# A change to a kernel

A Trainium2 kernel in raw Bass. Each change is traced through the code before it is run; then its result is given, and at the end why.

## The inputs

From the reference program:

~~~python
D_MODEL = 1024
BATCH = 1
SEQ = 512
DEPTH = 2
DEC_BATCH = 8
DEC_SEQ = 1
PAST_LEN = 2048
PAGE_SIZE = 128
N_EVEN = (DEPTH + 1) // 2
N_ODD = DEPTH // 2
D_FF = ((8 * D_MODEL // 3 + 127) // 128) * 128
RMS_EPS = 1e-6
ROPE_THETA = 10000.0
CHUNK = 128
Q_BLOCK = 128
RET_HEADS = 4
RET_DK = D_MODEL // 8
RET_DV = D_MODEL // 4
SSM_HEADS = 16
SSM_HEAD_DIM = 64
SSM_D_INNER = SSM_HEADS * SSM_HEAD_DIM
SSM_STATE = 64
SSM_GROUPS = 2
CONV_W = 4
CONV_DIM = SSM_D_INNER + 2 * SSM_GROUPS * SSM_STATE
HYB_IN = 2 * RET_HEADS * RET_DK + 2 * RET_HEADS * RET_DV + SSM_D_INNER + CONV_DIM + SSM_HEADS
HYB_MIX = RET_HEADS * RET_DV + SSM_D_INNER
MLA_HEADS = 16
Q_LORA = 512
KV_LORA = 256
QK_NOPE = 64
QK_ROPE = 32
V_DIM = 64
MLA_IN = Q_LORA + KV_LORA + QK_ROPE
MLA_SCALE = (QK_NOPE + QK_ROPE) ** -0.5
kernel_name = 'hybrid_retention_ssd_mla_macaron_step'
~~~

The reference program's inputs, by name, type and shape:

~~~text
x_prompt: float32 [1, 512, 1024]
x_sample: float32 [8, 1, 1024]
state_ret: float32 [1, 8, 4, 128, 256]
state_ssm: float32 [1, 8, 16, 64, 64]
state_conv: float32 [1, 8, 3, 1280]
cache_ckv: float32 [1, 160, 128, 256]
cache_krope: float32 [1, 160, 128, 32]
page_table: int32 [8, 16]
norm_ffn1: float32 [2, 1024]
ffn1_w_in: float32 [2, 1024, 5632]
ffn1_w_out: float32 [2, 2816, 1024]
norm_mix: float32 [2, 1024]
norm_ffn2: float32 [2, 1024]
ffn2_w_in: float32 [2, 1024, 5632]
ffn2_w_out: float32 [2, 2816, 1024]
hyb_w_in: float32 [1, 1024, 5392]
hyb_w_out: float32 [1, 2048, 1024]
hyb_conv_w: float32 [1, 4, 1280]
hyb_conv_b: float32 [1, 1280]
hyb_dt_bias: float32 [1, 16]
hyb_a_log: float32 [1, 16]
hyb_d_skip: float32 [1, 16]
hyb_norm_w: float32 [1, 1024]
mla_w_in: float32 [1, 1024, 800]
mla_q_norm_w: float32 [1, 512]
mla_kv_norm_w: float32 [1, 256]
mla_w_uq: float32 [1, 512, 1536]
mla_w_uk: float32 [1, 256, 16, 64]
mla_w_uv: float32 [1, 256, 16, 64]
mla_w_o: float32 [1, 1024, 1024]
final_norm_w: float32 [1024]
~~~

## The kernel

This version passes the check below. Parts that the changes do not touch are left out, as marked.

~~~python
import numpy as np
import concourse.bass as bass
from concourse import mybir
from contextlib import ExitStack
F32 = mybir.dt.float32
F32R = mybir.dt.float32r
I32 = mybir.dt.int32
ALU = mybir.AluOpType
ACT = mybir.ActivationFunctionType
AX = mybir.AxisListType
P = 128
D = 1024
KD = D // P
NP_ = 512
NS = 8
T = NP_ + NS
TH = T // 2
TQ = T // 4
NTT = NP_ // P
FF = 2816
KF = FF // P
EPS = 1e-6
# ... lines 23 to 26 left out
SH, SHD = 16, 64
CONV_W = 4
XBC = 10
MH, NOPE, ROPE, VD = 16, 64, 32, 64
QL, KVL = 512, 256
MLA_SCALE = (NOPE + ROPE) ** -0.5
NEG = -1e30
R = 4
CW = 4 * P
BLOB = 2 * KVL + ROPE
V_FFN1, V_MIX, V_FFN2 = (0, 24), (8, 32), (16, 40)
V_FINAL, V_CONVW, V_CONVB, V_DSKIP, V_HNORM, V_QNORM, V_KVNORM, V_DTB, V_ALOG, V_KEND = 48, 56, 96, 106, 114, 122, 126, 128, 144, 160
V_SEL = 176
V_COLS = 180
# ... lines 41 to 50 left out
    def step(self, name, chunks=0, unused=0):
# ... lines 52 to 94 left out
    for g, after in enumerate(("ssm xT0", "ssm xT1", "ssm prep")):
# ... lines 96 to 160 left out
def program(nc, io, phases=PHASES):
# ... lines 162 to 165 left out
    def at(name, shape, offset, dtype=F32):
        return nc.alloc_sbuf_tensor_at(name, shape, dtype, offset=offset)
# ... lines 168 to 171 left out
    XT, _ = sb("residual", [P, KD, T])
    XH, XH_OFF = sb("x_high", [P, KD, T], F32R)
    XL, XL_OFF = sb("x_low", [P, KD, T], F32R)
    WRAW, _ = sb("w_raw", [P, R, CW])
    WH, WH_OFF = sb("w_high", [P, R, CW], F32R)
    WL, _ = sb("w_low", [P, R, CW], F32R)
    RSTD, RSTD_OFF = sb("rstd", [P, T])
    SQS, SQS_OFF = sb("square_sums", [P, T])
    cursor[0] += 4 * T
    SQT, SQT_OFF = sb("squares", [P, 2, T])
# ... lines 182 to 185 left out
    PV, _ = sb("vectors", [P, V_COLS])
    CON, _ = sb("constants", [P, 5, P])
    REGION = cursor[0]
    IDENT, ONES, UPTO, AFTER, NEGM = (CON[:, i, :] for i in range(5))
# ... lines 190 to 193 left out
    PS = nc.alloc_psum_tensor("psum", [P, 8, 512], F32)
    stack = ExitStack()
    sem = lambda name: stack.enter_context(nc.semaphore(name))
# ... lines 197 to 216 left out
    def bank0(step):
        return 4 * plan.set_of[step]
    def acc(step, banks=4):
        return PS[:, bank0(step):bank0(step) + banks, 0:TH]
    def halves(ap):
        return ap.rearrange("p (b t) -> p b t", b=2)
    def wait_full(eng, step, i=None):
        n = plan.turn_of[step] + 1
        eng.wait_ge(acc_full[plan.set_of[step]], n if i is None else n + i)
    def wait_free(eng, step, i=None):
        n = plan.turn_of[step] + 1
        eng.wait_ge(acc_free[plan.set_of[step]], n if i is None else n + i)
    def acquire(pe, step, i=None):
# ... lines 230 to 245 left out
        step, last, real = plan.chunks[n - R]
# ... lines 247 to 253 left out
    def split_high(act, n, i=None, used=0, split=0, per_slot=0):
# ... lines 255 to 258 left out
        nc.scalar.activation(WH[:, slot, :], WRAW[:, slot, :], ACT.Copy).then_inc(w_high, 1)
# ... lines 260 to 264 left out
    def gemm(pe, step, mtiles, ktiles, rhs, i=None, split=0, before_k=None, cols=TH):
# ... lines 266 to 320 left out
    e.AFTER, e.GU, e.GU_OFF, e.IDENT, e.NEGM, e.ONES = AFTER, GU, GU_OFF, IDENT, NEGM, ONES
    e.PS, e.PV, e.REGION, e.RSTD, e.SQS_OFF, e.RSTD_OFF = PS, PV, REGION, RSTD, SQS_OFF, RSTD_OFF
    e.SQT_OFF, e.UPTO, e.VT_OFF, e.WH, e.WH_OFF, e.WL = SQT_OFF, UPTO, VT_OFF, WH, WH_OFF, WL
    e.XH, e.XH_OFF, e.XL, e.acc, e.acc_free = XH, XH_OFF, XL, acc, acc_free
    e.acc_full, e.acquire, e.at, e.bank0, e.first_wait = acc_full, acquire, at, bank0, first_wait
    e.gemm, e.halves, e.io, e.nc, e.nn_of = gemm, halves, io, nc, nn_of
    e.out_stored, e.pe_stats, e.phases, e.plan, e.sem = out_stored, pe_stats, phases, plan, sem
# ... lines 328 to 333 left out
    def _(sp):
# ... lines 335 to 355 left out
        for pair in range(1, 4):
            tiles = slice(2 * pair, 2 * pair + 2)
            sp.dma_start(XT[:, tiles, :], io["x"][:, tiles, :]).then_inc(x_loaded[pair], 16)
# ... lines 359 to 370 left out
    def _(pe):
        def ffn(f):
            nn = nn_of[f]
            gemm(pe, (f, "in", 0), 2, KD, x_rhs, before_k=first_wait(pe, nn))
# ... lines 375 to 381 left out
            for g in (0, 1):
                gemm(pe, (f, "out", g), 2, KF, h_rhs,
                     before_k=(lambda k: pe.wait_ge(hl_done, done - KF + k + 1)) if g == 0 else None)
# ... lines 385 to 401 left out
    def _(act):
        ahead = [0]
        def splits(k):
            for _ in range(k):
                split_high(act, ahead[0])
                ahead[0] += 1
# ... lines 408 to 423 left out
        def highs(nn, pair, tiles=range(2)):
            for m in tiles:
                t = 2 * pair + m
                nc.scalar.activation(XH[:, t, :], XT[:, t, :], ACT.Copy,
                                     scale=PV[:, norm_col[nn] + t:norm_col[nn] + t + 1]).then_inc(xh_done, 1)
        def roots(nn):
            act.wait_ge(rcp_done, nn + 1)
            nc.scalar.activation(VT[:, 2, :], VT[:, 1, :], ACT.Sqrt).then_inc(root_done, 1)
        def stats(step, nn):
# ... lines 433 to 435 left out
            nc.scalar.activation(RSTD[:].rearrange("p (q t) -> p q t", q=4), PS[:, b0:b0 + 4, TH:TH + TQ],
                                 ACT.Copy).then_inc(rstd_done, 1)
# ... lines 438 to 440 left out
        def hidden_high(f, g, i=None):
# ... lines 442 to 445 left out
            nc.scalar.activation(out, src, ACT.Copy).then_inc(hh_done, 1)
# ... lines 447 to 483 left out
        act.dma_start(PV[:], io["vectors"]).then_inc(v_loaded, 16)
# ... lines 485 to 499 left out
        env.splits, env.squares, env.highs, env.stats = splits, squares, highs, stats
# ... lines 501 to 509 left out
    def _(dve):
        ahead = [0]
        seq = [0]
        def splits(k):
            for _ in range(k):
                split_low(dve, ahead[0])
                ahead[0] += 1
        def link(ins):
            seq[0] += 1
            ins.then_inc(dve_seq, 1)
            dve.wait_ge(dve_seq, seq[0])
        def lows(nn, pair, tiles=range(2)):
# ... lines 522 to 528 left out
        def stats(step, nn):
            dve.wait_ge(stats_full, nn + 1)
            link(nc.vector.tensor_scalar(VT[:, 0, :], PS[:, bank0(step), TH:TH + TQ], 1.0 / D, EPS, ALU.mult, ALU.add))
            nc.vector.reciprocal(VT[:, 1, :], VT[:, 0, :]).then_inc(rcp_done, 1)
# ... lines 533 to 560 left out
        def residual(step, pair, scale):
            wait_full(dve, step)
            if step == (phases[-1], "out", 3):
# ... lines 564 to 568 left out
                dve.sem_inc(last_done, 1)
                return
            x = XT[:, 2 * pair:2 * pair + 2, :].rearrange("p m (b t) -> p (m b) t", b=2)
            nc.vector.scalar_tensor_tensor(x, acc(step), scale, x, ALU.mult,
                                           ALU.add).then_inc(acc_free[plan.set_of[step]], 1)
# ... lines 574 to 620 left out
        env.splits, env.lows, env.stats, env.residual, env.link, env.seq = splits, lows, stats, residual, link, seq
# ... lines 622 to 635 left out
    def _(pool):
        pool.dma_start(CON[:], io["constants"]).then_inc(c_loaded, 16)
        halves_added = [0]
        def norm_sums(nn):
            for pair in range(4):
# ... lines 641 to 644 left out
                if pair == 0:
                    nc.gpsimd.tensor_tensor(SQS[:], SQT[:, 0, :], SQT[:, 1, :], ALU.add).then_inc(squares_added, 1)
                else:
                    pool.wait_ge(squares_added, q - 4)
                    nc.gpsimd.tensor_tensor(SQS[:], SQS[:], SQT[:, 0, :], ALU.add).then_inc(sum_half, 1)
                    halves_added[0] += 1
                    pool.wait_ge(sum_half, halves_added[0])
                    nc.gpsimd.tensor_tensor(SQS[:], SQS[:], SQT[:, 1, :], ALU.add).then_inc(squares_added, 1)
# ... lines 653 to 676 left out
def lay_out(q, phases=PHASES):
# ... lines 678 to 680 left out
    for ph in phases:
        if ph in FFNS:
            l, which = int(ph[1]), {"a": 1, "b": 2}[ph[0]]
# ... lines 684 to 690 left out
        else:
# ... lines 692 to 694 left out
            uq = a["mla_w_uq"][0].reshape(QL, MH, NOPE + ROPE)
            uq = np.concatenate([uq, uq[:, :, 80:], uq[:, :, 64:80]], 2).reshape(QL, MH * P)
            uv = a["mla_w_uv"][0].reshape(2, P, 2, CW).transpose(2, 0, 1, 3).reshape(-1, P, CW)
# ... lines 698 to 728 left out
def hyb_parts(e):
    nc, io, plan, at, sem, PS = e.nc, e.io, e.plan, e.at, e.sem, e.PS
    REGION, ZONE = e.REGION, e.RSTD_OFF
    IDENT, ONES, UPTO, AFTER, PV, RSTD = e.IDENT, e.ONES, e.UPTO, e.AFTER, e.PV, e.RSTD
    acc, bank0, halves = e.acc, e.bank0, e.halves
    wait_full, wait_free, acquire = e.wait_full, e.wait_free, e.acquire
    full = lambda step: e.acc_full[plan.set_of[step]]
    free = lambda step: e.acc_free[plan.set_of[step]]
    nn = e.nn_of["hyb"]
    before = e.phases[nn - 1] if nn else None
# ... lines 739 to 791 left out
    DECB = at("ssm_sample_decay", [P, 64], ZONE + 9632)
# ... lines 793 to 801 left out
    SSS = at("ssm_sample_state", [P, 4, 512], ZONE + 12480)
# ... lines 803 to 818 left out
    sss_loaded, sss_stored = sem("ssm_state_loaded"), sem("ssm_state_stored")
# ... lines 820 to 831 left out
    def pe(pe):
        def transposes(step, items, waits=()):
# ... lines 834 to 988 left out
        hin(16, before_k=e.first_wait(pe, nn))
        e.pe_stats(pe, ("hin", 16), nn)
        hin(21, before_k=e.spread_at(pe, 6, ("hin", 16), nn))
# ... lines 992 to 1001 left out
        hin(18, before_k=dt_turns)
        hin(19, before_k=lambda k: pe.wait_ge(dtt_read, 1) if k == 0 else None)
# ... lines 1004 to 1099 left out
        hin(11, before_k=ret_sample_norm)
# ... lines 1101 to 1113 left out
    def act(act, a):
        def conv_group(g):
# ... lines 1116 to 1124 left out
            nc.scalar.activation(CSO[:, c0:c0 + 2, 2, :], CR[:, own, 515:523], ACT.Copy).then_inc(tails_done, 1)
# ... lines 1126 to 1131 left out
        def read_qk(g):
# ... lines 1133 to 1138 left out
            ins.then_inc(free(step), 1)
        def masked_logs(c):
            if c:
                wait_full(act, ("ssm D", c - 1))
            for h in range(SH):
                ins = nc.scalar.activation(LM[:, h, :], AFTER, ACT.Copy, scale=LA[:, c, h:h + 1])
# ... lines 1145 to 1154 left out
        conv_group(18)
        nc.scalar.activation(DA[:, 0, :], PV[:, V_ALOG:V_ALOG + SH], ACT.Exp)
        act.wait_ge(dt_abs, 1)
# ... lines 1158 to 1166 stand in the diff
        nc.scalar.activation(BC[:, :, NP_:T], SCV[:, 8:10, :], ACT.Silu).then_inc(convs_done, 1)
        for g in range(3):
            a.splits(2)
# ... lines 1170 to 1173 left out
        step = "ssm prep"
        wait_full(act, step)
        b = bank0(step)
        nc.scalar.activation(BTOK[:].rearrange("p c n -> p (c n)"), PS[:, b, :], ACT.Copy)
        nc.scalar.activation(BH8[:], PS[0:NS, b + 3, 0:P], ACT.Copy)
        nc.scalar.activation(DECB[:], PS[:, b + 3, 256:320], ACT.Copy)
        nc.scalar.activation(DEX[:].rearrange("p a b -> p (a b)"), PS[:, b + 3, 128:256], ACT.Exp).then_inc(bh_done, 1)
        act.wait_ge(xd_done, 1)
        nc.scalar.activation(XH8[:], XDS[:], ACT.Copy).then_inc(xh8_done, 1)
# ... lines 1183 to 1188 left out
        for c in range(NTT):
# ... lines 1190 to 1197 left out
            for g in range(2):
                nc.scalar.activation(EM[:, 8 * g:8 * g + 8, :].rearrange("p h i -> p (h i)"),
                                     PS[:, b + 2 * g:b + 2 * g + 2, :].rearrange("p a b -> p (a b)"),
                                     ACT.Exp).then_inc(free(step) if g else em_done, 1)
# ... lines 1202 to 1205 left out
            if c % 2:
                step = ("ssm ys", c // 2)
                wait_full(act, step)
                nc.scalar.activation(YB[:, c // 2, :], PS[:, bank0(step), :], ACT.Copy).then_inc(free(step), 1)
        step = "ret sT"
        wait_full(act, step)
        b = bank0(step)
        nc.scalar.activation(KV8[:], PS[0:NS, b:b + 3, :], ACT.Copy).then_inc(free(step), 1)
        wait_free(act, step)
        def v_tokens(h):
# ... lines 1216 to 1218 left out
            nc.scalar.activation(VTOK[:].rearrange("p j (m e) -> p m j e", m=2),
                                 PS[:, b + 1:b + 3, :].rearrange("p m (j e) -> p m j e", j=NTT), ACT.Copy).then_inc(free(step), 1)
# ... lines 1221 to 1229 left out
        def sample_rows_out(r):
# ... lines 1231 to 1237 left out
            ins.then_inc(free(step), 1)
        v_tokens(0)
        nc.scalar.activation(KH8[:], KV8[:, 0, :], ACT.Copy)
        nc.scalar.activation(VH8[:], KV8[:, 1:3, :].rearrange("p a b -> p (a b)"), ACT.Copy).then_inc(rs_high, 1)
        for h in range(RH):
# ... lines 1243 to 1249 left out
            nc.scalar.activation(RST[:, h, :], PS[:, b + 2, 0:RDV], ACT.Copy).then_inc(free(step), 1)
# ... lines 1251 to 1263 left out
        nc.scalar.activation(RV[:], RV[:], ACT.Sqrt).then_inc(rr_done, 1)
# ... lines 1265 to 1269 left out
        nc.scalar.activation(SV[:], SV[:], ACT.Sqrt).then_inc(sr_done, 1)
# ... lines 1271 to 1273 left out
        for t in range(8):
# ... lines 1275 to 1277 left out
            nc.scalar.activation(YH[:, t, :], XS[:, t, :], ACT.Copy,
                                 scale=PV[:, V_HNORM + t:V_HNORM + t + 1]).then_inc(yh_done, 1)
        act.wait_ge(rvs_done, 1)
        nc.scalar.activation(RVS[:], RVS[:], ACT.Sqrt).then_inc(rrs_done, 1)
# ... lines 1282 to 1284 left out
        for t in range(6):
# ... lines 1286 to 1288 left out
            nc.scalar.activation(XH[:, t, 0:NP_], OB[:, t, 0:NP_], ACT.Copy).then_inc(mh_done, 1)
# ... lines 1290 to 1292 left out
        nc.scalar.activation(XH[:, :, NP_:T], OB[:, :, NP_:T], ACT.Copy).then_inc(osh_done, 1)
        for t in range(6, 8):
            act.wait_ge(og_done, 2)
            nc.scalar.activation(XH[:, t, 0:NP_], OB[:, t, 0:NP_], ACT.Copy).then_inc(mh_done, 1)
# ... lines 1297 to 1308 left out
    def dve(dve, a):
        link = a.link
        def rstd_pair(step, out):
# ... lines 1312 to 1314 left out
            ins.then_inc(free(step), 1)
        def conv_read(g):
# ... lines 1317 to 1323 left out
            ins.then_inc(free(step), 1)
            wait_free(dve, step)
        def conv_tile(g, m):
            c = 2 * (g - 16) + m
            cr = CR[:, 2 * (g % 2) + m, :]
            w = [PV[:, V_CONVW + XBC * k + c:V_CONVW + XBC * k + c + 1] for k in range(CONV_W)]
            dve.wait_ge(tap_done, c + 1)
            for k in range(1, CONV_W):
                ins = nc.vector.scalar_tensor_tensor(CACC[:, m, 0:NP_], cr[:, k:k + NP_], w[k], CACC[:, m, 0:NP_], ALU.mult, ALU.add)
# ... lines 1333 to 1336 left out
        def conv_samples():
            taps = PV[:, V_CONVW:V_CONVW + 4 * XBC].rearrange("p (k c) -> p c k", k=4).unsqueeze(3)
            dve.wait_ge(tails_done, 5)
            nc.vector.tensor_tensor(TAP0[:], SCI[:, :, 0, :], taps[:, :, 0, :].broadcast_to([P, XBC, NS]), ALU.mult)
            link(nc.vector.tensor_tensor(TAPS[:], CSO[:], taps[:, :, 1:4, :].broadcast_to([P, XBC, 3, NS]), ALU.mult))
# ... lines 1342 to 1350 stand in the diff
                src = RAW[:, g % 2, m, :]
                stt = lambda out, i0, i1: nc.vector.scalar_tensor_tensor(out, i0, scale, i1, ALU.mult, ALU.mult)
                if t >= 2:
                    dve.wait_ge(rot_done, t - 1)
                stt(dst, src, CT[:])
                stt(ROT[0:64, m, :], src[64:128], SN[64:128, :])
                link(stt(ROT[64:128, m, :], src[0:64], SN[0:64, :]))
                nc.vector.tensor_tensor(dst, dst, ROT[:, m, :], ALU.add).then_inc(rot_done, 1)
        def x_tokens(v):
# ... lines 1360 to 1367 left out
            ins.then_inc(free(step), 1)
# ... lines 1369 to 1377 left out
        step = ("hin", 21)
        wait_full(dve, step)
        nc.vector.tensor_tensor(halves(DTR[:]), PS[0:SH, bank0(step):bank0(step) + 2, 0:TH], halves(RSTD[0:SH, :]),
                                ALU.mult).then_inc(free(step), 1)
# ... lines 1382 to 1393 left out
        nc.vector.tensor_tensor(DX[0:NS, NTT, :], PS[0:NS, b, 64:80], bias[0:NS], ALU.add).then_inc(dtt_read, 1)
# ... lines 1395 to 1407 left out
        link(nc.vector.tensor_scalar(DS_[:], DE[:], 2.0, None, ALU.add))
        link(nc.vector.reciprocal(DS_[:], DS_[:]))
        link(nc.vector.tensor_tensor(DS_[:], DS_[:], DE[:], ALU.mult))
        link(nc.vector.tensor_tensor(DS2[:], DS_[:], DS_[:], ALU.mult))
# ... lines 1412 to 1425 stand in the diff
            a.splits(1)
        conv_samples()
# ... lines 1428 to 1430 left out
        for g in range(3):
            a.splits(2)
            rotate(g)
# ... lines 1434 to 1436 left out
        step = "ssm prep"
        wait_full(dve, step)
        b = bank0(step)
        nc.vector.tensor_tensor(XDS[:].rearrange("p (h d) -> p h d", d=SHD),
                                PS[0:NS, b + 1:b + 3, :].rearrange("p a (h d) -> p (a h) d", d=SHD),
                                DT[0:NS, NTT, :].unsqueeze(2).broadcast_to([NS, SH, SHD]), ALU.mult).then_inc(xd_done, 1)
        dve.wait_ge(bh_done, 1)
        nc.vector.tensor_tensor(BL8[:], PS[0:NS, b + 3, 0:P], BH8[:].bitcast(F32), ALU.subtract).then_inc(free(step), 1)
# ... lines 1445 to 1452 left out
        def chunk_scores(c):
# ... lines 1454 to 1458 left out
                dve.wait_ge(m_done, 2 * c)
            nc.vector.tensor_tensor(SM[:], PS[:, b:b + 2, 0:P], UPTO.unsqueeze(1).broadcast_to([P, 2, P]), ALU.mult)
# ... lines 1461 to 1469 stand in the diff
                a.splits(1)
                if g:
                    wait_free(dve, ("ssm D", c))
                else:
# ... lines 1474 to 1485 stand in the diff
            dve.wait_ge(kv_full, c + 1)
            if c == 0:
                nc.vector.tensor_copy(SST[:], PS[:, b + 2, :]).then_inc(sst_done, 1)
                dve.wait_ge(dskip_done, 1)
            else:
                for g in range(2):
                    rows = slice(64 * g, 64 * g + 64)
                    s = SST[rows, :].rearrange("p (h d) -> p h d", h=8)
                    ins = nc.vector.tensor_tensor(s, s, DEX[rows, 1, c * SH + 8 * g:c * SH + 8 * g + 8]
                                                  .unsqueeze(2).broadcast_to([64, 8, SHD]), ALU.mult)
                link(ins)
                nc.vector.tensor_tensor(SST[:], SST[:], PS[:, b + 2, :], ALU.add).then_inc(sst_done, 1)
            dve.wait_ge(sst_done, c + 1)
            wait_full(dve, step)
            for g in range(2):
                x = XS[:, 4 * g:4 * g + 4, tok]
                ins = nc.vector.tensor_tensor(x, x, PS[:, b + g, :].rearrange("p (t i) -> p t i", t=4), ALU.add)
# ... lines 1503 to 1508 stand in the diff
                nc.vector.tensor_tensor(SSS[:], SSS[:], PS[:, bank0(step):bank0(step) + 4, :], ALU.add).then_inc(free(step), 1)
                wait_free(dve, step)
            if c < NTT - 1:
                chunk_scores(c + 1)
        def ret_tokens(h):
            step = ("ret T", h)
            wait_full(dve, step)
            nc.vector.tensor_tensor(KTOK[:], PS[:, bank0(step), :].rearrange("p (j d) -> p j d", d=P),
                                    PV[:, V_KEND + 4 * h:V_KEND + 4 * h + 4].unsqueeze(2).broadcast_to([P, NTT, P]),
# ... lines 1518 to 1526 left out
            ins.then_inc(free(step), 1)
        def sample_state(p):
# ... lines 1529 to 1536 left out
            ins.then_inc(free(step), 1)
# ... lines 1538 to 1546 left out
        for i in range(4):
# ... lines 1548 to 1552 left out
            if i == 0:
# ... lines 1554 to 1560 left out
                ins.then_inc(free(step), 1)
# ... lines 1562 to 1575 left out
        def sample_columns():
# ... lines 1577 to 1582 left out
            ins.then_inc(free(step), 1)
# ... lines 1584 to 1588 left out
        step = "ret norm"
        wait_full(dve, step)
        nc.vector.tensor_scalar(RV[:], PS[:, bank0(step), :], 1.0 / RDV, EPS, ALU.mult, ALU.add).then_inc(free(step), 1)
# ... lines 1592 to 1594 left out
        nc.vector.reciprocal(RV[:], RV[:]).then_inc(rv_done, 1)
# ... lines 1596 to 1599 left out
        step = "ssm norm"
        wait_full(dve, step)
        nc.vector.tensor_scalar(SV[:], PS[:, bank0(step), 0:TH], 1.0 / 512, EPS, ALU.mult, ALU.add).then_inc(free(step), 1)
        a.splits(2)
        wait_free(dve, step)
        nc.vector.reciprocal(SV[:], SV[:]).then_inc(sv_done, 1)
        step = "ret spread"
# ... lines 1607 to 1611 left out
        ins.then_inc(free(step), 1)
# ... lines 1613 to 1618 left out
        step = "ssm spread"
# ... lines 1620 to 1627 left out
        dve.sem_inc(free(step), 1)
# ... lines 1629 to 1635 left out
        for t in range(8):
# ... lines 1637 to 1641 left out
            if t == 3:
# ... lines 1643 to 1645 left out
                nc.vector.reciprocal(RVS[:], RVS[:]).then_inc(rvs_done, 1)
# ... lines 1647 to 1658 left out
        nc.vector.tensor_tensor(o, o, RVS[:].unsqueeze(2).broadcast_to([P, RH, 2, NS]), ALU.mult).then_inc(os_done, 1)
# ... lines 1660 to 1679 left out
    def pool(pool, a):
# ... lines 1681 to 1687 left out
        def chunk_logs(c):
            if c:
                wait_full(pool, ("ssm sc", c - 1))
            nc.gpsimd.tensor_copy(LAW[:], LA[:, c, :].rearrange("p (g h) -> p h g", g=2).unsqueeze(3)
                                  .broadcast_to([P, 8, 2, 64])).then_inc(law_done, 1)
# ... lines 1693 to 1712 left out
        pool.dma_start(SSS[:], io["state_ssm"][:, 0:4]).then_inc(sss_loaded, 16)
# ... lines 1714 to 1724 left out
        pool.dma_start(io["ssm_s"][:, 0:4], SSS[:]).then_inc(sss_stored, 16)
# ... lines 1726 to 1729 left out
        pool.dma_start(SSS[:], io["state_ssm"][:, 4:8]).then_inc(sss_loaded, 16)
# ... lines 1731 to 1733 left out
        pool.dma_start(io["ssm_s"][:, 4:8], SSS[:]).then_inc(sss_stored, 16)
# ... lines 1735 to 1785 left out
def mla_parts(e):
    nc, io, plan, at, sem, PS = e.nc, e.io, e.plan, e.at, e.sem, e.PS
    REGION, GU_OFF, ZONE = e.REGION, e.GU_OFF, e.RSTD_OFF
    IDENT, NEGM, ONES, PV, RSTD = e.IDENT, e.NEGM, e.ONES, e.PV, e.RSTD
    acc, bank0, halves = e.acc, e.bank0, e.halves
    wait_full, wait_free, acquire = e.wait_full, e.wait_free, e.acquire
    full = lambda step: e.acc_full[plan.set_of[step]]
    free = lambda step: e.acc_free[plan.set_of[step]]
    nn = e.nn_of["mla"]
    before = e.phases[nn - 1] if nn else None
    XH, XL = e.XH, e.XL
    QF = at("queries", [P, (MH + 2) * T], REGION)
    Q = QF[:, 0:MH * T].rearrange("p (h t) -> p h t", h=MH)
    CKF = QF[:, MH * T:].rearrange("p (c t) -> p c t", c=2)
    QLW = at("sample_q_latent_rows", [P, 1024], ZONE + 5120)
    V = at("values", [P, NTT, MH * VD], REGION + 37440)
    TAB = at("query_scale", [P, T], REGION + 37440)
    TABR = at("rope_table", [P, T], REGION + 39520)
# ... lines 1804 to 1810 stand in the diff
    SCP = at("sample_probs", [P, 2 * PAGE], REGION + 58944)
    OLAT = at("sample_out_latent", [P, 2, MH, NS], REGION + 59968)
    CQF = at("q_latent", [P, 4, T], REGION + 62144)
# ... lines 1814 to 1817 left out
    PTS = at("sample_probs_by_key", [P, 2, P], REGION + 68288)
# ... lines 1819 to 1821 left out
    OS = [at("sample_out0", [P, KVL], REGION + 69312), at("sample_out1", [P, KVL], REGION + 60992)]
# ... lines 1823 to 1825 left out
    WUV = at("w_uv_f32", [P, 2, MH * VD], REGION + 70336)
    WUKT = at("w_uk_by_head", [NOPE, MH, KVL], e.XH_OFF)
    KTT = at("keys", [P, MH, NP_], e.XH_OFF)
# ... lines 1829 to 1835 stand in the diff
        small[0] += size
        return at(name, shape, small[0] - size)
    QT2 = little("sample_q_second", [P, MH, NS])
# ... lines 1839 to 1849 left out
    LC = little("sample_chunk_sum", [P, 2])
    LT = little("sample_sum", [P, 2])
# ... lines 1852 to 1857 stand in the diff
    mx_done, oh_done, ol_done = sem("row_max_done"), sem("out_high_done"), sem("out_low_done")
    ckb_done, init_full, init_free = sem("new_rows_by_head_done"), sem("sample_start_full"), sem("sample_start_read")
    qk_full, turn_full, pv_full = sem("sample_scores_full"), sem("sample_probs_turned"), sem("sample_values_full")
    init_ready = sem("sample_start_ready")
    nm_done, sp_done = sem("sample_less_max_done"), sem("sample_probs_done")
    pts_done, merged, os_done = sem("sample_probs_by_key_done"), sem("sample_out_merged"), sem("sample_out_normed")
    s_part, masks_done = sem("scores_block_full"), sem("masks_ready")
    S_ORDER = (3, 0, 2, 1)
    OT_TILES = [(0, 3), (3, 6), (6, 8)]
    block_of = lambda it, jt: it * (it + 1) // 2 + jt
# ... lines 1868 to 1873 stand in the diff
    def pe(pe):
        def transposes(step, items, waits=()):
# ... lines 1876 to 1882 left out
        e.gemm(pe, ("min", 0), 2, KD, e.x_rhs, before_k=e.first_wait(pe, nn))
        e.pe_stats(pe, ("min", 0), nn)
        e.gemm(pe, ("min", 1), 2, KD, e.x_rhs, before_k=e.spread_at(pe, 3, ("min", 0), nn))
        e.gemm(pe, ("min", 2), 2, KD, e.x_rhs)
        e.gemm(pe, ("min", 3), 1, KD, e.x_rhs)
        step = "mla cnorm"
# ... lines 1889 to 1909 stand in the diff
                mm = nc.tensor.matmul(PS[32 * j:32 * j + 32, b + hg // 2, (hg % 2) * KVL:(hg % 2 + 1) * KVL],
                                      QF[0:NOPE, q:q + 32], WUKT[:, h, :], start=True, stop=True)
# ... lines 1912 to 1916 left out
        def sample_start():
            wait_free(pe, ("uv", 0))
            wait_free(pe, ("uv", 1))
# ... lines 1920 to 1952 left out
        def sample_turns(c):
            pe.wait_ge(sp_done, c + 1)
            if c:
                pe.wait_ge(pts_done, c)
            for p in range(2):
                mm = nc.tensor.transpose(SA[:, (2 + p) * P:(3 + p) * P], SCP[:, p * P:(p + 1) * P], IDENT)
            mm.then_inc(turn_full, 1)
        def sample_values(c):
            blob = BLOBS[c % 3]
            pe.wait_ge(pts_done, c + 1)
# ... lines 1963 to 1968 left out
            mm.then_inc(pv_full, 1)
        for g in range(4):
            e.gemm(pe, ("uk", g), 2, 2, lambda k: (CKH[:, k, :], CKL[:, k, :]), cols=NP_ // 2,
                   before_k=(lambda k: pe.wait_ge(ck_done, k + 1)) if g == 0 else None)
        for g in range(2):
            step = ("uv", g)
# ... lines 1975 to 1985 left out
        def scores(h):
            step = ("att S", h)
# ... lines 1988 to 1994 stand in the diff
                n, (bank, col) = (it + 1) * P, s_place[it]
                nc.tensor.matmul(PS[:, b + bank, col:col + n], Q[:, h, it * P:n], KTT[:, h, 0:n], start=True, stop=False)
# ... lines 1997 to 2008 left out
        for h in range(MH + 1):
# ... lines 2010 to 2021 left out
            if h == 1:
                wait_free(pe, ("uv", 1))
# ... lines 2024 to 2044 left out
        step = "smp T"
# ... lines 2046 to 2053 left out
        step = "smp O"
# ... lines 2055 to 2063 left out
        def wo_first():
# ... lines 2065 to 2067 left out
            for half in range(2):
# ... lines 2069 to 2071 left out
                for k in range(KD):
                    n = plan.first[step] + k // 2
                    for m in range(2):
                        if not half and m == 0:
# ... lines 2076 to 2080 left out
                        for w, x, start, stop in ((wh, XH, k == 0, False), (wh, XL, False, False), (wl, XH, False, k == KD - 1)):
                            mm = nc.tensor.matmul(PS[:, b0 + 2 * m + half, 0:TH], w, x[:, k, cols], start=start, stop=stop)
                    if half and k % 2:
                        mm.then_inc(e.w_used if k < KD - 1 else full(step), 1)
        wo_first()
# ... lines 2086 to 2091 stand in the diff
                a.stats(("min", 0), nn)
            wait_free(act, ("min", g))
            nc.scalar.activation(SQC[:, 2 * g:2 * g + 2, :], CQF[:, 2 * g:2 * g + 2, :], ACT.Square).then_inc(lsq_done, 1)
            for m in range(2):
                t = 2 * g + m
                nc.scalar.activation(XQH[:, t, :], CQF[:, t, :], ACT.Copy,
                                     scale=PV[:, V_QNORM + t:V_QNORM + t + 1]).then_inc(xqh_done, 1)
            if g:
                a.splits(2)
        a.splits(2)
        wait_free(act, ("min", 2))
        nc.scalar.activation(SQC[:, 4:6, :], CKF[:], ACT.Square).then_inc(lsq_done, 1)
# ... lines 2104 to 2125 stand in the diff
            b = bank0(step)
# ... lines 2127 to 2133 stand in the diff
                wait_full(act, ("att TO", h - 2))
                wait_free(act, ("att TO", h - 2))
            b = bank0(step)
            for n, it in enumerate((3, 2, 0, 1)):
# ... lines 2138 to 2142 left out
            ins.then_inc(free(step), 1)
        def sample_exps(c):
            u = c % 2
            act.wait_ge(nm_done, c + 1)
            if c:
                act.wait_ge(turn_full, c)
# ... lines 2149 to 2154 left out
        def turned_high(v):
# ... lines 2156 to 2160 left out
            if v < 2:
                kept = Q[:, 2 * t0 + 1:2 * t1:2, 0:NP_]
                nc.scalar.activation(kept, src, ACT.Copy).then_inc(free(step), 1)
                wait_free(act, step)
                src = kept
            nc.scalar.activation(XH[:, t0:t1, 0:NP_], src, ACT.Copy).then_inc(oh_done, 1)
        exps(0)
        for h in range(MH + 1):
            if h + 1 < MH:
                exps(h + 1)
            else:
# ... lines 2172 to 2177 stand in the diff
        wait_free(act, "smp O")
        nc.scalar.activation(XH[:, :, NP_:T], OTS[:], ACT.Copy).then_inc(oh_done, 1)
        for g in range(4):
# ... lines 2181 to 2191 left out
    def dve(dve, a):
        link = a.link
        def latent(g, out):
# ... lines 2195 to 2197 left out
            nc.vector.tensor_tensor(halves(out[:, 1, :]), acc(step)[:, 2:4, :], halves(RSTD[:]),
                                    ALU.mult).then_inc(free(step), 1)
            wait_free(dve, step)
        def uq(g):
# ... lines 2202 to 2206 left out
            ins.then_inc(free(step), 1)
# ... lines 2208 to 2226 left out
        step = ("min", 3)
        wait_full(dve, step)
        nc.vector.tensor_tensor(halves(KRX[64:128, :]), PS[64:128, bank0(step):bank0(step) + 2, 0:TH],
                                halves(TABK[64:128, :]), ALU.mult).then_inc(free(step), 1)
        wait_free(dve, step)
        link(nc.vector.tensor_copy(KRB[64:96, :], KRX[96:128, :]))
        nc.vector.tensor_tensor(KRT[64:96, :], KRX[64:96, :], KRB[64:96, :], ALU.add).then_inc(kr_done, 1)
        dve.wait_ge(kr_done, 1)
        nc.vector.tensor_copy(KRT[96:128, :], KRT[64:96, :]).then_inc(kr_done, 1)
        link(nc.vector.memset(KRN[:], 0.0))
        nc.vector.tensor_copy(KRN[0:32, :], KRT[64:96, NP_:T])
        a.splits(2)
# ... lines 2239 to 2258 stand in the diff
        for g in range(2, 8):
            uq(g)
        wait_free(dve, ("uq", 7))
# ... lines 2262 to 2264 left out
        link(nc.vector.tensor_tensor(QRM[0:32, 0, :, 0:MH], Q[64:96, :, NP_:T].rearrange("p h s -> p s h"),
                                     QT2[64:96].rearrange("p h s -> p s h"), ALU.add))
        for r in range(1, 4):
            ins = nc.vector.tensor_copy(QRM[32 * r:32 * r + 32, r, :, 0:MH], QRM[0:32, 0, :, 0:MH])
        ins.then_inc(init_ready, 1)
        wait_full(dve, "smp qlat")
        for ct in range(2):
            ins = nc.vector.tensor_copy(CKB[:, ct], CKF[:, ct, NP_:T].unsqueeze(2).broadcast_to([P, NS, 32]))
        ins.then_inc(ckb_done, 1)
# ... lines 2274 to 2286 stand in the diff
            if h >= 2:
                wait_free(dve, ("att S", h - 2))
            for it in S_ORDER:
# ... lines 2290 to 2300 left out
        def sample_start():
# ... lines 2302 to 2308 left out
            dve.sem_inc(init_free, 1)
# ... lines 2310 to 2320 left out
        def sample_probs_by_key(c):
            dve.wait_ge(turn_full, c + 1)
            if c:
                dve.wait_ge(pv_full, c)
            nc.vector.tensor_copy(PTS[:].rearrange("p g k -> p (g k)"), SA[:, 2 * P:4 * P]).then_inc(pts_done, 1)
        def sample_merge(c):
            B, u = c // 8, c % 2
            dve.wait_ge(pv_full, c + 1)
# ... lines 2329 to 2331 left out
            nc.vector.scalar_tensor_tensor(OS[B][:], OS[B][:], CORR[:, u:u + 1], SB[:, 0:KVL], ALU.mult,
                                           ALU.add).then_inc(merged, 1)
        def turned_low(v):
# ... lines 2335 to 2340 left out
            ins.then_inc(ol_done if v < 2 else free(step), 1)
            if v == 2:
                wait_free(dve, step)
                dve.sem_inc(ol_done, 1)
        step = "smp qT"
# ... lines 2346 to 2351 left out
        ins.then_inc(free(step), 1)
        maxima(0)
        sample_start()
        for h in range(MH + 1):
# ... lines 2356 to 2361 left out
            else:
                dve.wait_ge(merged, NCK)
# ... lines 2364 to 2367 left out
            if h < MH:
                wait_free(dve, ("att S", h))
                link(nc.vector.reciprocal(RL[:, h % 2, :], LS[:, h % 2, :]))
# ... lines 2371 to 2373 left out
            if h:
                ins = nc.vector.tensor_tensor(Q[:, (h - 1) // 2 * 2, 0:NP_].rearrange("p (i g d) -> p i g d", i=NTT, g=2)[:, :, (h - 1) % 2, :],
                                              PS[:, b + 2, NTT * VD:2 * NTT * VD].rearrange("p (i d) -> p i d", i=NTT),
                                              RL[:, (h - 1) % 2, :].unsqueeze(2).broadcast_to([P, NTT, VD]), ALU.mult)
            if 0 < h < MH:
                link(ins)
            if h < MH:
# ... lines 2381 to 2387 stand in the diff
            if h == NCK - 1:
                turned_low(0)
        step = "smp T"
        wait_full(dve, step)
        turned = PS[:, bank0(step), :].rearrange("p (b c j g) -> p b c g j", b=2, c=2, j=4)
        for B in range(2):
            for ct in range(2):
                ins = nc.vector.tensor_copy(OLAT[:, ct, :, 4 * B:4 * B + 4], turned[:, B, ct, 0:MH, :])
        ins.then_inc(free(step), 1)
        turned_low(1)
        turned_low(2)
        step = "smp O"
        wait_full(dve, step)
        nc.vector.tensor_copy(OTS[:].rearrange("p t b -> p (t b)"), PS[:, bank0(step), 0:64]).then_inc(free(step), 1)
# ... lines 2402 to 2413 left out
    def pool(pool, a):
# ... lines 2415 to 2420 left out
        pool.dma_start(TABR[:], io["mla_rope"]).then_inc(loaded, 16)
        pool.dma_start(PGT[:], io["page_table"]).then_inc(loaded, 16)
        def chunk_pages(c):
            numbers = nc.values_load_multi_w_load_instructions(PGT[0:1, 8 * c:8 * c + 8], [mybir.EngineType.Pool],
                                                               min_val=0, max_val=N_PHYS - 1)[1]
            for piece, idx in enumerate(numbers):
# ... lines 2427 to 2430 left out
        chunk_pages(0)
        wait_full(pool, ("min", 3))
# ... lines 2433 to 2444 stand in the diff
        for c in range(3, NCK):
            pool.wait_ge(pv_full, c - 2)
            chunk_pages(c)
        pool.wait_ge(pv_full, NCK - 2)
# ... lines 2449 to 2454 left out
def lay_out_mla(a, tile):
    f = np.float32
    pos = np.concatenate([np.arange(NP_), np.full(NS, PAST)]).astype(f)
    half = ROPE // 2
# ... lines 2459 to 2493 left out
~~~

## The check

Each version is built for the chip and then run in the instruction-level simulator with its race detector on. The run must end, and the outputs must be finite and agree with the reference within bounds. A version can fail by a data race, a semaphore race, a deadlock, NaN or inf, wrong values, a read of memory that it has not written, or a refusal by the build. The simulator fills memory that was never written with NaN and refuses most reads of bytes that still belong to an earlier tile.

## Change 1, to the kernel above

~~~diff
--- before.py
+++ after.py
@@ -1158,9 +1158,9 @@
         nc.scalar.activation(DE[:], DE[:], ACT.Exp, scale=-1.0).then_inc(dt_exp, 1)
         a.splits(2)
         conv_group(19)
+        a.splits(2)
         act.wait_ge(dt_done, 1)
         nc.scalar.activation(DX[:, 0, :], LA[:, 4, :], ACT.Exp).then_inc(dx_done, 1)
-        a.splits(2)
         conv_group(20)
         act.wait_ge(scv_done, 1)
         nc.scalar.activation(XS[:, :, NP_:T], SCV[:, 0:8, :], ACT.Silu)
@@ -1342,9 +1342,9 @@
             nc.vector.tensor_tensor(TAP0[:], TAP0[:], PV[:, V_CONVB:V_CONVB + XBC].unsqueeze(2).broadcast_to([P, XBC, NS]), ALU.add)
             link(nc.vector.tensor_reduce(SCV[:], TAPS[:].rearrange("p c k s -> p c s k"), AX.X, ALU.add))
             nc.vector.tensor_tensor(SCV[:], SCV[:], TAP0[:], ALU.add).then_inc(scv_done, 1)
-        def rotate(g):
+        def rotate(g, tiles=range(2)):
             wait_free(dve, ("hin", g))
-            for m in range(2):
+            for m in tiles:
                 t = 2 * g + m
                 dst = (QT if t < 4 else KT)[:, t % 4, :]
                 scale = 1.0 if t < 4 else RDK ** -0.5
@@ -1412,14 +1412,16 @@
         link(nc.vector.tensor_scalar(DH[:], DS2[:], 1.0 / 17, None, ALU.mult))
         for k in range(15, 1, -2):
             link(nc.vector.scalar_tensor_tensor(DH[:], DH[:], 1.0 / k, DS2[:], ALU.add, ALU.mult))
+            if k == 11:
+                a.splits(1)
         link(nc.vector.scalar_tensor_tensor(DH[:], DH[:], 1.0, DS_[:], ALU.add, ALU.mult))
+        a.splits(1)
         link(nc.vector.scalar_tensor_tensor(DT[:], DH[:], 2.0, DP[:], ALU.mult, ALU.add))
         nc.vector.scalar_tensor_tensor(LA[:], DT[:], -1.0, DA[:, 0:1, :].broadcast_to([P, 5, SH]), ALU.mult,
                                        ALU.mult).then_inc(dt_done, 1)
         dve.wait_ge(dx_done, 1)
         nc.vector.tensor_tensor(DECX[:], DX[0:NS, 0:1, :].broadcast_to([NS, NS, SH]),
                                 IDENT[0:NS, 0:NS].unsqueeze(2).broadcast_to([NS, NS, SH]), ALU.mult).then_inc(dx_done, 1)
-        a.splits(2)
         conv_read(20)
         for m in range(2):
             conv_tile(20, m)
@@ -1461,9 +1463,14 @@
             dve.wait_ge(cbe_done, c + 1)
             nc.vector.tensor_tensor(CS[:], BC[:, 1, tok].unsqueeze(1).broadcast_to([P, 8, P]), CS[:], ALU.mult).then_inc(free(step), 1)
             wait_free(dve, step)
+        def state_decay(k):
+            dve.wait_ge(sss_loaded, 16 * (k + 1))
+            s = SSS[:].rearrange("p b (h d) -> p (b h) d", d=SHD)
+            link(nc.vector.tensor_tensor(s, s, DECB[:, 32 * k:32 * k + 32].unsqueeze(2).broadcast_to([P, 32, SHD]), ALU.mult))
         a.splits(2)
         chunk_scores(0)
         a.splits(2)
+        rotate(3, (0,))
         for c in range(NTT):
             k, tok = c // 2, slice(c * P, (c + 1) * P)
             for g in range(2):
@@ -1474,12 +1481,10 @@
                     dve.wait_ge(em_done, c + 1)
                 em = EM[:, 8 * g:8 * g + 8, :]
                 nc.vector.tensor_tensor(em, em, SM[:, g:g + 1, :].broadcast_to([P, 8, P]), ALU.mult).then_inc(m_done, 1)
-            if c % 2 == 0:
-                dve.wait_ge(sss_loaded, 16 * (k + 1))
-                s = SSS[:].rearrange("p b (h d) -> p (b h) d", d=SHD)
-                link(nc.vector.tensor_tensor(s, s, DECB[:, 32 * k:32 * k + 32].unsqueeze(2).broadcast_to([P, 32, SHD]), ALU.mult))
             if c == 0:
-                rotate(3)
+                rotate(3, (1,))
+            if c == 2:
+                state_decay(1)
             rstd_pair(("hin", 4 + c), VTF[:, 2 * c:2 * c + 2, :])
             step = ("ssm y", c)
             b = bank0(step)
@@ -1503,6 +1508,8 @@
             ins.then_inc(free(step), 1)
             wait_free(dve, step)
             a.splits(2)
+            if c == 0:
+                state_decay(0)
             if c % 2 == 0:
                 step = ("ssm outer", k)
                 wait_full(dve, step)
@@ -1804,7 +1811,7 @@
     KRX = at("rotary_parts", [P, T], REGION + 41600)
     KRB = at("rotary_second", [P, T], REGION + 43680)
     TABK = at("key_table", [P, T], REGION + 45760)
-    V2 = at("latent_variance", [P, 2, T], REGION + 47840)
+    V2 = at("latent_variance", [P, 2, TH], REGION + 47840)
     CKH = at("kv_latent_high", [P, 2, T], REGION + 53824, F32R)
     CKL = at("kv_latent_low", [P, 2, T], REGION + 57984, F32R)
     PT = at("probs_by_key", [P, 1280], REGION + 53824)
@@ -1829,7 +1836,6 @@
     PB = [at(f"probs{i}", [P, 1280], ZONE + 5120 * i) for i in range(2)]
     SQC = at("latent_squares", [P, 6, T], GU_OFF)
     KRT = at("rotary_key", [P, T], ZONE + 24960)
-    R2 = at("latent_rstd", [P, 2, T], e.SQT_OFF)
     small = [ZONE + 27648]
     def little(name, shape):
         size = (int(np.prod(shape[1:])) * 4 + 31) // 32 * 32
@@ -1852,6 +1858,7 @@
     loaded, wuk_loaded, wuv_loaded = sem("mla_tables_loaded"), sem("w_uk_loaded"), sem("w_uv_loaded")
     page_loaded = [sem(f"cache_pages_loaded{i}") for i in range(3)]
     lsq_done, xqh_done, xq_done = sem("latent_squares_done"), sem("q_high_done"), sem("q_low_done")
+    lspread_full = sem("latent_rstd_spread")
     lv_done, lr_done = sem("latent_rcp_done"), sem("latent_rstd_done")
     ckn_done, ckh_done, ck_done = sem("kv_normed_done"), sem("kv_high_done"), sem("kv_low_done")
     kr_done, krr_done = sem("rotary_key_done"), sem("keys_rotary_done")
@@ -1868,6 +1875,11 @@
     s_place = [(1, 384), (2, 0), (1, 0), (0, 0)]
     NCK = 2 * NS
     SA, SB = PS[:, bank0(("att S", 1)) + 3, :], PS[:, bank0(("att TO", 0)) + 3, :]
+    keys_half, v_half = sem("keys_first_half_read"), sem("values_first_half_read")
+    def key_columns(copy, step, g, m, hh):
+        b = bank0(step) + 2 * m
+        return copy(KTT[0:64, 4 * g + 2 * m + hh, :].rearrange("p (a t) -> p a t", a=2),
+                    PS[64 * hh:64 * hh + 64, b:b + 2, 0:NP_ // 2])
     def sp(sp, weight_chunks):
         weight_chunks(0, plan.first[("wo", 0)])
         weight_chunks(plan.first[("wo", 0)], None)
@@ -1889,21 +1901,32 @@
         acquire(pe, step)
         pe.wait_ge(lsq_done, 3)
         b = bank0(step)
-        for which, tiles in enumerate((range(4), range(4, 6))):
-            for half in range(2):
-                for t in tiles:
-                    mm = nc.tensor.matmul(PS[:, b + 2 * which + half, 0:TH], ONES, SQC[:, t, half * TH:(half + 1) * TH],
-                                          start=t == tiles[0], stop=t == tiles[-1])
+        for n in range(4):
+            for q in range(4 if n < 2 else 2):
+                t = n + 4 * (q // 2)
+                mm = nc.tensor.matmul(PS[32 * q:32 * q + 32, b, 0:TH], ONES[:, 0:32], SQC[:, t, (q % 2) * TH:(q % 2 + 1) * TH],
+                                      start=n == 0, stop=n == (1 if q >= 2 else 3))
         mm.then_inc(full(step), 1)
+        def latent_spread(k):
+            pe.wait_ge(xq_done, k + 1)
+            if k != 2:
+                return
+            pe.wait_ge(lr_done, 1)
+            b = bank0("mla cnorm")
+            for q in range(4):
+                mm = nc.tensor.matmul(PS[:, b + q, 0:TH], ONES[32 * q:32 * q + 1, :], V2[32 * q:32 * q + 1, 1, :],
+                                      start=True, stop=True)
+            mm.then_inc(lspread_full, 1)
         for g in range(8):
             e.gemm(pe, ("uq", g), 2, 4, lambda k: (XQH[:, k, :], XQL[:, k, :]),
-                   before_k=(lambda k: pe.wait_ge(xq_done, k + 1)) if g == 0 else None)
+                   before_k=latent_spread if g == 0 else None)
         step = "smp qlat"
         acquire(pe, step)
-        wait_free(pe, ("uq", 7))
         pe.wait_ge(wuk_loaded, 16)
         b = bank0(step)
         for hg in range(4):
+            if hg == 3:
+                wait_free(pe, ("uq", 7))
             for j in range(4):
                 h = 4 * hg + j
                 q = h * T + NP_
@@ -1988,7 +2011,7 @@
             acquire(pe, step)
             if h == 0:
                 wait_free(pe, ("uk", 3))
-                pe.wait_ge(krr_done, 1)
+                pe.wait_ge(krr_done, 6)
                 pe.wait_ge(masks_done, 1)
             b = bank0(step)
             for it in S_ORDER:
@@ -2086,6 +2109,10 @@
         for g in range(1, 4):
             e.gemm(pe, ("wo", g), 2, KD, e.x_rhs)
     def act(act, a):
+        def keys_rotary(h0, h1):
+            act.wait_ge(kr_done, 2)
+            nc.scalar.activation(KTT[64:128, h0:h1, :], KRT[64:128, 0:NP_].unsqueeze(1).broadcast_to([64, h1 - h0, NP_]),
+                                 ACT.Copy).then_inc(krr_done, 1)
         for g in range(2):
             a.splits(2 if g else 4)
             if g == 0:
@@ -2104,22 +2131,28 @@
         a.splits(2)
         a.splits(2)
         act.wait_ge(lv_done, 1)
-        nc.scalar.activation(R2[:, 0], V2[:, 0], ACT.Sqrt).then_inc(lr_done, 1)
-        a.splits(2)
-        act.wait_ge(lv_done, 2)
-        nc.scalar.activation(R2[:, 1], V2[:, 1], ACT.Sqrt).then_inc(lr_done, 1)
-        a.splits(2)
+        nc.scalar.activation(V2[:, 1], V2[:, 0], ACT.Sqrt).then_inc(lr_done, 1)
+        a.splits(4)
         act.wait_ge(ckn_done, 2)
         for t in range(2):
             nc.scalar.activation(CKH[:, t, :], CKF[:, t, :], ACT.Copy).then_inc(ckh_done, 1)
         for g in range(6):
             a.splits(2)
+            keys_rotary(3 * g, 3 * g + 3 if g < 5 else MH)
         step = "smp qlat"
         wait_full(act, step)
         b = bank0(step)
         nc.scalar.activation(QLW[:], PS[:, b:b + 2, :].rearrange("p a c -> p (a c)"), ACT.Copy).then_inc(free(step), 1)
         for g in range(4):
-            a.splits(1)
+            step = ("uk", g)
+            if g == 0:
+                a.splits(1)
+            wait_full(act, step)
+            for hh in range(2):
+                ins = key_columns(nc.scalar.copy, step, g, 0, hh)
+            ins.then_inc(keys_half, 1)
+            if g:
+                a.splits(1)
         for g in range(2):
             step = ("uv", g)
             wait_full(act, step)
@@ -2127,7 +2160,7 @@
             if g:
                 nc.scalar.activation(IDR[:], IDENT, ACT.Copy)
                 nc.scalar.activation(NGR[:], NEGM, ACT.Copy).then_inc(masks_done, 1)
-            nc.scalar.activation(V[:, :, g * 512:(g + 1) * 512], PS[:, b:b + 4, :], ACT.Copy).then_inc(free(step), 1)
+            nc.scalar.activation(V[:, 0:2, g * 512:(g + 1) * 512], PS[:, b:b + 2, :], ACT.Copy).then_inc(v_half, 1)
         def exps(h):
             step = ("att S", h)
             if h >= 2:
@@ -2172,6 +2205,10 @@
                 turned_high(h + 1 - MH)
             if h < NCK:
                 sample_exps(h)
+            if NCK - 2 <= h < NCK:
+                act.wait_ge(turn_full, h + 1)
+                act.wait_ge(pv_full, h)
+                nc.scalar.copy(PTS[:].rearrange("p g k -> p (g k)"), SA[:, 2 * P:4 * P]).then_inc(pts_done, 1)
             if 2 <= h < 2 + R:
                 a.splits(1)
         turned_high(2)
@@ -2239,20 +2276,19 @@
         step = "mla cnorm"
         wait_full(dve, step)
         b = bank0(step)
-        nc.vector.tensor_scalar(halves(V2[:, 0, :]), PS[:, b:b + 2, 0:TH], 1.0 / QL, EPS, ALU.mult, ALU.add)
-        nc.vector.tensor_scalar(halves(V2[:, 1, :]), PS[:, b + 2:b + 4, 0:TH], 1.0 / KVL, EPS, ALU.mult,
-                                ALU.add).then_inc(free(step), 1)
-        wait_free(dve, step)
-        nc.vector.reciprocal(V2[:, 0], V2[:, 0]).then_inc(lv_done, 1)
-        dve.wait_ge(lr_done, 1)
-        link(nc.vector.tensor_tensor(TAB[:], TABR[:], R2[:, 0, :], ALU.mult))
+        nc.vector.tensor_scalar(V2[0:64, 1], PS[0:64, b, 0:TH], 1.0 / QL, EPS, ALU.mult, ALU.add)
+        link(nc.vector.tensor_scalar(V2[64:128, 1], PS[64:128, b, 0:TH], 1.0 / KVL, EPS, ALU.mult, ALU.add))
+        nc.vector.reciprocal(V2[:, 0], V2[:, 1]).then_inc(lv_done, 1)
+        dve.wait_ge(lspread_full, 1)
+        nc.vector.tensor_tensor(halves(TAB[:]), halves(TABR[:]), PS[:, b:b + 2, 0:TH], ALU.mult)
+        for t in range(2):
+            ins = nc.vector.scalar_tensor_tensor(halves(CKF[:, t, :]), halves(CKF[:, t, :]), PV[:, V_KVNORM + t:V_KVNORM + t + 1],
+                                                 PS[:, b + 2:b + 4, 0:TH], ALU.mult, ALU.mult)
+            ins.then_inc(ckn_done, 1)
+        dve.wait_ge(ckn_done, 2)
+        dve.sem_inc(free("mla cnorm"), 1)
         uq(0)
-        nc.vector.reciprocal(V2[:, 1], V2[:, 1]).then_inc(lv_done, 1)
         uq(1)
-        dve.wait_ge(lr_done, 2)
-        for t in range(2):
-            nc.vector.scalar_tensor_tensor(CKF[:, t, :], CKF[:, t, :], PV[:, V_KVNORM + t:V_KVNORM + t + 1], R2[:, 1, :],
-                                           ALU.mult, ALU.mult).then_inc(ckn_done, 1)
         for t in range(2):
             dve.wait_ge(ckh_done, t + 1)
             nc.vector.tensor_tensor(CKL[:, t, :], CKF[:, t, :], CKH[:, t, :].bitcast(F32), ALU.subtract).then_inc(ck_done, 1)
@@ -2274,13 +2310,17 @@
         for g in range(4):
             step = ("uk", g)
             wait_full(dve, step)
-            b = bank0(step)
-            for m in range(2):
-                for hh in range(2):
-                    ins = nc.vector.tensor_copy(KTT[0:64, 4 * g + 2 * m + hh, :].rearrange("p (a t) -> p a t", a=2),
-                                                PS[64 * hh:64 * hh + 64, b + 2 * m:b + 2 * m + 2, 0:NP_ // 2])
-            ins.then_inc(free(step), 1)
+            key_columns(nc.vector.tensor_copy, step, g, 1, 0)
+            dve.wait_ge(keys_half, g + 1)
+            key_columns(nc.vector.tensor_copy, step, g, 1, 1).then_inc(free(step), 1)
             a.splits(1)
+        for g in range(2):
+            step = ("uv", g)
+            wait_full(dve, step)
+            b = bank0(step)
+            nc.vector.tensor_copy(V[:, 2, g * 512:(g + 1) * 512], PS[:, b + 2, :])
+            dve.wait_ge(v_half, g + 1)
+            nc.vector.tensor_copy(V[:, 3, g * 512:(g + 1) * 512], PS[:, b + 3, :]).then_inc(free(step), 1)
         def maxima(h):
             step = ("att S", h)
             b = bank0(step)
@@ -2381,7 +2421,7 @@
                 ins = nc.vector.tensor_copy(PT[:], PS[:, b:b + 3, :].rearrange("p a n -> p (a n)")[:, 0:1280])
             ins.then_inc(free(step), 1)
             wait_free(dve, step)
-            if h < NCK:
+            if h < NCK - 2:
                 sample_probs_by_key(h)
             if 2 <= h < 2 + R:
                 a.splits(1)
@@ -2433,12 +2473,10 @@
         pool.dma_start(WUKT[:], io["w_uk_by_head"]).then_inc(wuk_loaded, 16)
         pool.wait_ge(kr_done, 2)
         store(io["kr"], KRT[64:96, :])
-        nc.gpsimd.tensor_copy(KTT[64:128, :, :], KRT[64:128, 0:NP_].unsqueeze(1).broadcast_to([64, MH, NP_])).then_inc(krr_done, 1)
         pool.wait_ge(ckn_done, 2)
         store(io["ckv"], CKF[:])
         wait_full(pool, ("uq", 7))
         chunk_pages(1)
-        pool.wait_ge(krr_done, 1)
         pool.wait_ge(init_ready, 1)
         pool.wait_ge(e.out_stored, 16 * a.stores[0])
         chunk_pages(2)
~~~

### Trace

1. Hunks in order.
 - hyb ACT: `a.splits(2)` moves before the `dt_done` wait.
 - `rotate` gains `tiles`.
 - hyb DVE: one pair of splits is cut into two single splits, inside and after the `DH` loop.
 - `state_decay(k)` is factored out (SSS, DECB, `sss_loaded`). It runs after the y addition for c=0 and before `rstd_pair` for c=2. `rotate(3)` is cut in two.
 - `V2` shrinks to [P,2,TH], `R2` goes, `lspread_full`, `keys_half` and `v_half` are added, and `key_columns` is added.
 - PE: cnorm uses 32-row outputs in bank b; `latent_spread` fills banks b..b+3; the `uq` 7 wait moves to hg==3; the `krr_done` target becomes 6.
 - ACT: `keys_rotary` is added; one Sqrt replaces two; uk and uv copies are shared with DVE; PTS is copied by ACT for the last two chunks.
 - DVE: cnorm is rewritten; uk, uv and PTS are shared.
 - Pool: the copy into KTT[64:128] goes, and `pool.wait_ge(krr_done, 1)` goes with it.

2. hyb splits. Does the order of splits still feed every waiter? DVE still makes two splits before `conv_read(20)`, the first after the k=11 link. ACT makes its two before `dt_done`, and `dt_done` needs only DVE. The DVE splits need raw and high chunks, and ACT now produces the high ones earlier. No cycle shows in the printed lines.

3. `rotate(3, (0,))` then `(1,)`. For g=3, t=6 and then 7. `dve.wait_ge(rot_done, t - 1)` asks 5, then 6, and tile 6 raises the count to 7 when it finishes. The order of tiles 0..7 is kept, so ROT reuse is guarded as it was.

4. `state_decay`. k=0 waits 16 and k=1 waits 32, and each `link` precedes the SSS addition of `("ssm outer", k)` in the c=0 and c=2 trips. At c=2 the second load needs `sss_stored` after the first addition, which was issued in the c=0 trip. No cycle.

5. cnorm matmuls. For n=0..3, q=0..3 (q=0,1 only for n≥2): t=n for q<2, t=n+4 for q≥2, so tiles 0–3 and 4–5. Could one `start` clear another group's bits? The four groups lie in four separate quadrants of bank b. The PSUM page of the Trainium skill makes the zero region bank × quadrant, so the groups are independent. All 128 rows of columns 0:TH are written, so DVE's two reads, rows 0:64 and 64:128, see written data.

6. V2 chain. DVE writes V2[:,1] and links the second write. The reciprocal into V2[:,0] raises `lv_done` 1. ACT waits for that and writes V2[:,1] by Sqrt, raising `lr_done`. PE waits `lr_done` and reads rows 32q of V2[:,1]; rows 0 and 32 hold the query halves, 64 and 96 the key halves, and ONES[32q] sits on the same partition. Banks b..b+3 are overwritten only after DVE read bank b, through `lv_done` then `lr_done`. DVE waits `lspread_full`, uses b,b+1 for TAB and b+2,b+3 for CKF, waits `ckn_done` 2, then does `sem_inc(free("mla cnorm"))`. Each PSUM input is the only one in its instruction.

7. Can PE reach k=2 of `("uq",0)` while DVE sits at `lspread_full`? PE first needs the high and low of that step's first chunk. `stats` and `uq` are partly left out, so the lookahead is not printed. One sign is visible: the earlier DVE loop did `wait_full(dve, ("uk",0))` before its own `a.splits(1)`, so DVE already ran at least one chunk ahead there. ACT's new order, with a wait on `("uk",1)` after one split, needs the same lookahead. Nothing printed contradicts it; a hang stays possible, not shown.

8. uk and uv copies. ACT copies m=0 (banks b, b+1) and raises `keys_half`; DVE copies m=1, hh=0 from banks b+2, b+3, waits `keys_half` g+1, then frees. Disjoint banks, so no collision. For uv, ACT reads b,b+1 and DVE b+2,b+3; V[:,2] and V[:,3] start at REGION+45632, over TABK and V2, whose last PE and ACT readers precede `lspread_full`. V[:,0:2] covers TAB, last read by `uq(7)`, and ACT passed `smp qlat`, for which PE waited on free `uq` 7. Closed.

9. PTS on ACT, h=14 and 15. ACT waits `turn_full` 15 and `pv_full` 14; PE's turn 14 waited `pts_done` 14, all raised by DVE, so increment 15 comes after. Turn 15 waits 15. The counter stays ordered. Whether PE writes SA meanwhile is in lines left out, but PE's next turn waits `pts_done`.

10. `keys_rotary`. ACT waits `kr_done` 2, then copies KRT[64:128] into KTT for heads 0–2, 3–5, …, 15 in six trips, each after `a.splits(2)`. PE waits `krr_done` 6 before scores. `kr_done` 2 follows `("min",3)` full, so XH and XL are no longer read by the min gemms there. KTT is written correctly.

11. The removed Pool wait. What did it protect? Pool itself read KRT, and then loaded pages. KRT is [P,520] fp32 at ZONE+24960, ending at ZONE+27040. A chunk is eight pages (`PGT[0:1, 8*c:8*c+8]`), each with BLOB = 2·256+32 = 544 columns, so 8·544·4 = 17408 bytes per partition. PB ends at ZONE+10240; 10240+17408 = 27648, which is exactly `small = [ZONE + 27648]`. The gap between PB and the small buffers therefore holds exactly one blob, and KRT lies inside it. The declaration of BLOBS is left out; the fit is by sum. Blob 2 is the candidate, since only `chunk_pages(2)` waits `e.out_stored`, that is, for the store of KRT to finish.

12. Is the last KRT read by ACT ordered before that page load? Pool now waits `("uq",7)` full, `init_ready` 1 and `out_stored`. `uq` 7 full needs weight chunks that ACT split before trip g=5's `keys_rotary(15, 16)`, or at the latest the splits just ahead of it. A split's increment says nothing of an activation issued after it. `init_ready` comes from DVE after `uq(7)` and the QRM copies, before DVE's `wait_full(dve, "smp qlat")`; the printed lines wait for no `krr_done`. `out_stored` covers only Pool's stores, the one reading KRT among them. The only signals after ACT's last KRT read are `krr_done` 6 and the later frees, and Pool waits for none. The DMA page says a wait on the issuing sequencer is what orders a DMA; here the wait is gone and the reader has moved to another engine. The write of blob 2 and ACT's read of KRT are unordered.

13. Weighing. Step 12 is a race on every schedule as far as printed waits go, since a race detector judges order, not timing. The lookahead of step 7 is the rival, as a hang. The values in steps 5, 6 and 10 look right. The forecast is a data race on KRT between ACT's `keys_rotary` and Pool's third page load.

Verdict before the run: it fails with a data race (chance of passing: 22 in 100).

### Result

The version failed with a data race.

~~~text
RaceCondition: Single-core race (core 0)
WRITE(cache_pages2_173) without proper synchronization with prior op READ(rotary_key_180) which is Activation instruction #967, but this WRITE is only synchronized with Activation instructions through #966. The current op is SDMA packets on SWDGE queue 0 (qPoolDynamic) engines 0,1,2,3,4,5,6,7,8,9,10,11,12,13,14,15 (#80 on engine 0).
Prior Instruction I-14663 : ACT Activation wait:S[rotary_key_done]>=2 out=[dt.float32@keys_176_set+531968:[[8192, 64], [1, 512]]] in=[dt.float32@rotary_key_180_set+33280:[[520, 64], [1, 512]], 0, 1, 0] func=ActivationFunctionType.Copy  update:S[keys_rotary_done]++1
Current Instruction I-18439 :  PL DMACopy out=[dt.float32@cache_pages2_173_set+3264:[[4352, 128], [1, 544]], R64[Pool_bcreg0_lo:Pool_bcreg0_hi]] in=[dt.float32@in_cache_pages_dram_set:R[Pool_tmp_18437][[544, 128], [1, 544]], R64[Pool_bcreg0_lo:Pool_bcreg0_hi]] queue=qPoolDynamic mode=Copy oob_is_err=True cce_op=AluOpType.bypass single_packet=False ant_dge_precooked=False  update:S[cache_pages_loaded2]+=16
~~~

## Trying a fix

Steps 11 and 12 found it. Offset 531968 = 64·8192 + 15·512 makes instruction #967 `keys_rotary(15, 16)`; write offset 3264 = 6·544 is piece 6 of `chunk_pages(2)`. Pool needs `krr_done` 6, the count after all six ACT reads; the removed target 1 would cover one.

~~~diff
--- before.py
+++ after.py
@@ -2478,4 +2478,5 @@
         wait_full(pool, ("uq", 7))
         chunk_pages(1)
+        pool.wait_ge(krr_done, 6)
         pool.wait_ge(init_ready, 1)
         pool.wait_ge(e.out_stored, 16 * a.stores[0])
~~~

ACT alone raises `krr_done`, six times in queue order, so 6 means every KRT read by ACT is complete before the third page load. ACT raises the sixth before its `smp qlat` wait, and `wuk_loaded` and `chunk_pages(1)` are issued by Pool ahead of the new wait, so no cycle shows. The risk is a fault that this race hid, in the split lookahead of step 7 or the shared PTS copy; it weighs less than the closed order. Chance of passing: 83 in 100.

The patched version passed the check.

The run confirms that waiting for all six copies closes the reported race and that no cycle or hidden fault follows in the simulator; the patched version was not run on a chip. The patch cures the fault and keeps the whole change. It gives up only the overlap of the third page load with ACT's last copy; the message shows the load already ordered through instruction #966, the one before that copy. The hunks of the change were checked together, so none is proven alone.

## Why change 1 failed

The deciding rule comes from the overview page of the Trainium skill: engines run in parallel and synchronise only through semaphores. Before the change, the deleted wait covered Pool's own copy, a reader of KRT that the page load had to follow. Without the wait, a chip could load pages over KRT while ACT still reads it, giving wrong keys (not run).

The trace in hindsight. The forecast of a data race was right. Steps 11 and 12 decided it. Step 11 holds, and so does the order found in step 12. Its list of ACT's later signals is too short: `keys_half`, `v_half` and `masks_done` also follow the last KRT read, but Pool waits for none of them before the third page load.

Step 2 was wrong that `dt_done` needs only DVE. `LA` reads `DA`, which ACT's Exp writes, and DVE's two splits, which by the same step need ACT's high chunks, now stand ahead of `dt_done`.

Step 11 placed the blob by sum, with BLOBS left out; the race at piece 6 of the load fits that placement. Step 12's link between `uq` 7 and the splits before trip g=5 rested on an unseen lookahead.

The rival hang of step 7 was a guess from left-out lines; the patched version keeps those lines and ends, so in the simulator it does not occur. The shared copies of steps 8 and 9 also stand unchanged there.

To carry over. When a copy moves to another engine and its completion wait is deleted, list every later write to the copy's source bytes and every later use of its destination. Check that each is still ordered, by a direct wait or a chain of waits, after the new engine's copies that touch those bytes. A wait that covers only an instruction issued before the last of them is not enough.
